# A change to a kernel

A Trainium2 kernel in raw Bass. Each change is traced through the code before it is run; then its result is given, and at the end why.

## The inputs

From the reference program:

~~~python
D_MODEL = 1024
BATCH = 1
SEQ = 512
DEPTH = 2
NORM_EPS = 1e-6
N_BUCKETS = 32
MAX_DISTANCE = 128
N_ATTN_HEADS = 8
SSM_HEADS = 8
SSM_HEAD_DIM = 64
SSM_D_INNER = SSM_HEADS * SSM_HEAD_DIM
SSM_GROUPS = 2
SSM_STATE = 128
SSM_CONV = 4
SSM_CHUNK = 128
SSM_CONV_CH = SSM_D_INNER + 2 * SSM_GROUPS * SSM_STATE
DSA_HEADS = N_ATTN_HEADS
DSA_HEAD_DIM = 64
IDX_HEADS = 4
IDX_DIM = 64
DSA_TOPK = 256
DSA_Q_BLOCK = 128
EVEN_SPLITS = (SSM_D_INNER, SSM_CONV_CH, SSM_HEADS, DSA_HEADS * DSA_HEAD_DIM, DSA_HEAD_DIM, DSA_HEAD_DIM, IDX_HEADS * IDX_DIM, IDX_DIM, IDX_HEADS)
EVEN_COLS = sum(EVEN_SPLITS)
EVEN_MIX = SSM_D_INNER + DSA_HEADS * DSA_HEAD_DIM
NSA_HEADS = N_ATTN_HEADS
NSA_KV_GROUPS = 2
NSA_HEAD_DIM = 128
NSA_KV_DIM = NSA_KV_GROUPS * NSA_HEAD_DIM
CMP_BLOCK = 32
CMP_STRIDE = 16
SEL_BLOCK = 64
SEL_TOPN = 16
WINDOW = 512
NSA_Q_BLOCK = 32
ODD_SPLITS = (NSA_HEADS * NSA_HEAD_DIM,) + (NSA_KV_DIM,) * 6 + (3 * NSA_HEADS,)
ODD_COLS = sum(ODD_SPLITS)
~~~

The reference program's inputs, by name, type and shape:

~~~text
x: float32 [1, 512, 1024]
rel_bias: float32 [32, 8]
attn_norm: float32 [2, 1024]
ffn_norm: float32 [2, 1024]
even_w_in: float32 [1, 1024, 2508]
even_conv_w: float32 [1, 4, 1024]
even_conv_b: float32 [1, 1024]
even_dt_bias: float32 [1, 8]
even_a_log: float32 [1, 8]
even_d_skip: float32 [1, 8]
even_ssm_norm: float32 [1, 512]
even_q_norm: float32 [1, 64]
even_k_norm: float32 [1, 64]
even_w_out: float32 [1, 1024, 1024]
odd_w_in: float32 [1, 1024, 2584]
odd_q_norm: float32 [1, 128]
odd_kc_norm: float32 [1, 128]
odd_ks_norm: float32 [1, 128]
odd_kw_norm: float32 [1, 128]
odd_cmp_pos_k: float32 [1, 32, 128]
odd_cmp_pos_v: float32 [1, 32, 128]
odd_cmp_k_w1: float32 [1, 4096, 128]
odd_cmp_k_w2: float32 [1, 128, 128]
odd_cmp_v_w1: float32 [1, 4096, 128]
odd_cmp_v_w2: float32 [1, 128, 128]
odd_w_out: float32 [1, 1024, 1024]
moe_router_group: float32 [2, 1024, 4]
moe_router_expert: float32 [2, 4, 1024, 8]
moe_w_gate: float32 [2, 32, 1024, 512]
moe_w_up: float32 [2, 32, 1024, 512]
moe_w_down: float32 [2, 32, 512, 1024]
~~~

## The kernel

This version passes the check below. Parts that the changes do not touch are left out, as marked.

~~~python
from contextlib import ExitStack, contextmanager
import numpy as np
import concourse.bass as bass
from concourse import mybir
F32 = mybir.dt.float32
BF16 = mybir.dt.bfloat16
I32 = mybir.dt.int32
ALU = mybir.AluOpType
ACT = mybir.ActivationFunctionType
AX = mybir.AxisListType
P = 128
SEQ, DM = 512, 1024
NT = SEQ // P
KD = DM // P
EPS = 1e-6
NEG = -1e30
CLAMP = 1e20
TAKEN = -3e38
NB, HEADS = 32, 8
BIAS_W = 2 * SEQ
TW = SEQ + P * (NT - 1)
SH, SD, SN, SG = 8, 64, 128, 2
# ... lines 23 to 40 left out
OG, OD = 2, 128
# ... lines 42 to 49 left out
MG, EPG = 4, 8
NE = MG * EPG
FF = 512
NA = 2 * SEQ
CAP = 64
AWAY = 1000
NX = (NA - 1) // (CAP + 1)
NBLK = NE + NX
ROWS = NBLK * CAP
NR = MG + NE
FH = FF // 2
EW = 2 * KD * FF + (FF // P) * DM
RING = 3
TRIPS = NE // RING
MORE = SEQ // CAP - 1
O_RING = 0
O_X = RING * EW
O_HT = O_X + NT * DM
O_ROWS = O_HT + KD * SEQ
# ... lines 69 to 85 left out
class Chain:
    def __init__(self, eng, sem):
        self.eng, self.sem, self.n, self.term = eng, sem, 0, None
# ... lines 89 to 95 left out
    def loose(self, ins):
        self.n += 1
        ins.then_inc(self.sem, 1)
# ... lines 99 to 117 left out
def past(name):
    return COUNTS_ON[name][1] if name in COUNTS_ON else 0
# ... lines 120 to 122 left out
    def sb(self, name, shape, dt=F32):
        return self.ctx.enter_context(self.nc.sbuf_tensor(name, shape, dt))
# ... lines 125 to 129 left out
def bcast_rows(ap, n, parts=P):
    return bass.AP(ap.tensor, ap.offset, [[0, parts], [1, n]])
def split(ap, *dims):
    names = "abcd"[:len(dims)]
    return ap.rearrange(f"p ({' '.join(names)}) -> p {' '.join(names)}", **dict(zip(names, dims)))
def build(nc, ins, out):
    ctx = ExitStack()
    with ctx:
        ctx.enter_context(nc.allow_non_contiguous_dma(reason="small parameters, channels onto partitions"))
        env = Env(nc, ctx)
        sb, S = env.sb, env.s
        dram = lambda name, shape: nc.dram_tensor(name, shape, F32, kind="Internal").ap()
        arena = sb("arena", [P, ARENA])
        bank = [ctx.enter_context(nc.psum_tensor(f"bank{n}", [P, 512], F32)) for n in range(8)]
        def at(off, *dims):
            n = int(np.prod(dims))
            return split(arena[:, off:off + n], *dims) if len(dims) > 1 else arena[:, off:off + n]
        bias_row_d = dram("bias_row_d", [HEADS, BIAS_W])
        y_d = [dram(f"y_d{n}", [2 * NA, 512]) for n in range(2)]
        ident = sb("ident", [P, P])
# ... lines 150 to 154 left out
        score_base = sb("score_base", [P, SEQ])
        minus1 = sb("minus1", [P, 3])
        nhalf = sb("nhalf", [P, 36])
# ... lines 158 to 164 left out
        gain = sb("gain", [P, DM])
        ss = sb("ss", [P, NT])
        rstd = sb("rstd", [P, NT])
        def half_of(ap):
            return ap.bitcast(BF16)
        HB = DM // 2
# ... lines 171 to 186 stand in the diff
            for i in range(NT):
                x_ready(act, i)
                nc.scalar.activation(rows[:, i, :], xt[:, i, :], ACT.Square,
# ... lines 190 to 201 stand in the diff
            nc.vector.scalar_tensor_tensor(rows[:, i, :], xt[:, i, :], rstd[:, i:i + 1], gain[:], ALU.mult,
                                           ALU.mult).then_inc(S("norm_row"), 1)
# ... lines 204 to 206 left out
        def turn_pe(pe, tag, src, ready, then=None):
            for i in range(NT + 1):
# ... lines 209 to 213 left out
                for half in range(2):
                    if i >= 2:
                        pe.wait_ge(S(f"turn_out{half}"), NT * TURN[tag] + i - 1)
# ... lines 217 to 219 left out
                    mm.then_inc(S("turned"), 1)
                if then and i >= 1:
                    then(i - 1)
        def turn_evac(eng, tag, dst, i, half):
            eng.wait_ge(S("turned"), 2 * NT * TURN[tag] + 2 * i + half + 1)
            d = dst[:, 4 * half:4 * half + 4, i * P:(i + 1) * P]
            b = split(bank[(2 * i + half) % 4][:, :], 4, P)
            ins_ = nc.vector.tensor_copy(d, b) if half else nc.scalar.activation(d, b, ACT.Copy)
            ins_.then_inc(S(f"turn_out{half}"), 1)
        def turned(eng, tag):
            eng.wait_ge(S("turn_out0"), NT * (TURN[tag] + 1))
            eng.wait_ge(S("turn_out1"), NT * (TURN[tag] + 1))
        TILE_PAIRS = ((0, NT - 1), tuple(range(1, NT - 1)))
        TILES = [i for pair in TILE_PAIRS for i in pair]
        score_bank = [bank[0], bank[1], bank[6], bank[7]]
        class Attention:
# ... lines 236 to 290 left out
            def turn(self, pe, u):
                if u["n"] - 2 in self.by_n:
                    self.copied(pe, self.by_n[u["n"] - 2])
                b = bank[2 + u["n"] % 2]
                if "m" in u:
                    pe.wait_ge(self.sem("ex"), u["a"] + 1)
                    for kt, w in self.tiles(u):
                        mm = nc.tensor.transpose(b[0:w, kt * P:(kt + 1) * P],
                                                 self.p[:, u["a"] % 4, kt * P:kt * P + w], ident[:])
                else:
                    self.finished(pe, u["needs"])
                    if u["ready"]:
                        pe.wait_ge(*u["ready"])
                    for k in range(4):
                        mm = nc.tensor.transpose(b[:, k * P:(k + 1) * P], u["src"][:, k * P:(k + 1) * P], ident[:])
                mm.then_inc(self.sem("tr"), 1)
# ... lines 307 to 328 left out
            def copy_out(self, eng, u):
                eng.wait_ge(self.sem("tr"), u["n"] + 1)
                b = bank[2 + u["n"] % 2]
                if "m" in u:
                    if u["a"] - 2 >= self.base["a"]:
                        eng.wait_ge(self.sem("pv"), u["a"] - 1)
                    w, nk = min(P, u["L"]), len(self.tiles(u))
                    d, s_ = self.pT[0:w, u["a"] % 2, 0:nk, :], split(b[0:w, 0:nk * P], nk, P)
                else:
                    d, s_ = u["dst"], split(b[:, :], 4, P)
                ins_ = nc.scalar.activation(d, s_, ACT.Copy) if u["copy"] == "act" else nc.vector.tensor_copy(d, s_)
                ins_.then_inc(self.sem(f"copied_{u['copy']}"), 1)
            def act(self, act):
                for t in range(len(self.all) + 2):
                    if t >= 2 and self.all[t - 2]["copy"] == "act":
                        self.copy_out(act, self.all[t - 2])
                    if t < len(self.seq) and "m" in self.seq[t]:
# ... lines 346 to 350 left out
                        nc.scalar.activation(p, p, ACT.Exp, bias=self.negm[:, u["a"] % 4:u["a"] % 4 + 1], scale=-1.0,
                                             accum_out=self.sums[:, u["m"] % 4, u["b"]:u["b"] + 1]).then_inc(self.sem("ex"), 1)
            def dve(self, dve, link):
                N = len(self.seq)
                for t in range(N + 5):
                    if t < N and "m" in self.seq[t]:
# ... lines 357 to 361 left out
                        ins_ = nc.vector.tensor_tensor_reduce(
                            out=self.p[:, u["a"] % 4, 0:L], in0=score_bank[u["a"] % 4][:, 0:L], in1=u["bias"],
                            scale=-1.0, scalar=3e38, op0=ALU.add, op1=ALU.min, accum_out=negm)
                        if u.get("clamp"):
                            link(ins_)
                            ins_ = nc.vector.tensor_scalar(negm, negm, CLAMP, None, ALU.min)
                        ins_.then_inc(self.sem("lg"), 1)
# ... lines 369 to 378 left out
            def pool(self, pool):
                for u in self.seq:
                    if u.get("b") == self.NB - 1:
# ... lines 382 to 392 stand in the diff
            nt = f"m{L}n"
            att.scored(pe, att.after["a"] - 1)
            def project(half, i):
# ... lines 396 to 400 left out
                if n >= 4:
                    pe.wait_ge(S(f"{tag}_add"), past(f"{tag}_add") + n - 3)
                for k in range(KD):
# ... lines 404 to 464 stand in the diff
            for half in range(2):
                for i in range(NT):
                    n = half * NT + i
                    dve.wait_ge(S(f"{tag}_mm"), past(f"{tag}_mm") + n + 1)
# ... lines 469 to 504 stand in the diff
        xtok = at(e0, NT, DI)
        btok = at(e0 + NT * DI, NT, SG * SN)
# ... lines 507 to 542 left out
        relb = sb("relb", [NB + 1, HEADS])
        conv_w = sb("conv_w", [P, TAPS, CT])
        conv_b = sb("conv_b", [P, CT])
# ... lines 546 to 554 stand in the diff
        EV_CHUNKS = [[(C_IQ, EVEN_COLS - C_IQ)], [(C_XBC, 512)], [(C_XBC + 512, 512)], [(C_Z, DI)], [(C_Q, HEADS * HD)]]
        W_TOK = IH * ID + ID
# ... lines 557 to 568 left out
        def even_sp(sp):
            for i in range(NT):
                sp.dma_start(xt[:, i, :], ins["x"][0, i * P:(i + 1) * P, :]).then_inc(S("x_in"), 16)
            sp.dma_start(gain[:], bcast_rows(ins["attn_norm"][0, :], DM)).then_inc(S("gain_in"), 16)
# ... lines 573 to 577 left out
            sp.dma_start(relb[0:NB, :], ins["rel_bias"]).then_inc(S("table_in"), 16)
            sp.dma_start(table[0:NB + 1, :], ins["bucket_table"]).then_inc(S("table_in"), 16)
            load_chunk(sp, 1, EV_CHUNKS, w_in, ew, "ep", CHUNK_JOBS)
            sp.dma_start(conv_b[:], ins["even_conv_b"][0].rearrange("(c p) -> p c", p=P)).then_inc(S("par_in"), 16)
# ... lines 582 to 879 left out
        def even_pool(pool):
# ... lines 881 to 914 left out
            for c in range(CT):
                pool.wait_ge(S("taps"), TAPS * (c + 1))
                for k in range(1, TAPS):
                    ins_ = g_.tensor_tensor(xbcS[:, c, :], xbcS[:, c, :], tap[c % 2][:, k - 1, :], ALU.add)
# ... lines 919 to 939 left out
        def even_dve(dve, link):
# ... lines 941 to 974 left out
            v_.tensor_tensor(to_end[:], alast[:], acum[:], ALU.subtract).then_inc(S("acum"), 1)
# ... lines 976 to 991 left out
            def ssm_row(i):
                dve.wait_ge(S("y_rstd"), i + 1)
                for g in range(SG):
                    cs = slice(g * 256, (g + 1) * 256)
                    ins_ = v_.scalar_tensor_tensor(rows_m[:, 0, i, cs], y_t[:, cs], ssg[:, g:g + 1], ssm_gain[:, cs],
# ... lines 997 to 1059 left out
        def mix_turn(tile, half, src, dst, needs, copy, ready=None):
# ... lines 1061 to 1097 left out
        assert o0 <= O_OW and 6 * SEQ <= 2 * OG * CB * NC
        ow = [at(O_OW + n * KD * 512, KD, 512) for n in range(3)]
# ... lines 1100 to 1106 stand in the diff
        qk_gain = sb("qk_gain", [P, 4])
        posT = sb("posT", [P, 2, CB])
# ... lines 1109 to 1115 left out
        def odd_sp(sp):
            sp.wait_ge(S("m_x"), 2 * NT)
            for n, name in enumerate(("odd_cmp_k_w1", "odd_cmp_v_w1")):
                sp.dma_start(cw1[n], ins[name][0].rearrange("(r d) h -> d r h", d=OD)).then_inc(S(f"cw1_in{n}"), 16)
            for n, name in enumerate(("odd_q_norm", "odd_ks_norm", "odd_kw_norm", "odd_kc_norm")):
                sp.dma_start(qk_gain[:, n:n + 1], ins[name][0].rearrange("(p c) -> p c", c=1)).then_inc(S("opar_in"), 16)
            for n, name in enumerate(("odd_cmp_pos_k", "odd_cmp_pos_v")):
                sp.dma_start(posT[:, n, :], ins[name][0].rearrange("r d -> d r")).then_inc(S("opar_in"), 16)
            for n, name in enumerate(("odd_cmp_k_w2", "odd_cmp_v_w2")):
                sp.dma_start(cw2[:, n, :], ins[name][0]).then_inc(S("opar_in"), 16)
# ... lines 1126 to 1130 left out
            sp.dma_start(o_wo[1], ins["odd_w_out"][0, :, 512:1024].rearrange("(k p) c -> p k c", p=P)).then_inc(S("oo_w1"), 16)
# ... lines 1132 to 1282 left out
        def odd_dve(dve, link):
            v_ = nc.vector
            norm_turns(dve, "n2")
            for i in range(NT):
                dve.wait_ge(S("op_ev"), past("op_ev") + K_K + i + 1)
                for q in range(2):
                    k_ = krows[:, q, i, :]
                    link(v_.tensor_tensor(ojunk, k_, k_, ALU.mult))
                    ins_ = v_.tensor_reduce(oss[:, i, HEADS + 2 * q:HEADS + 2 * q + 2], split(ojunk, OG, OD), AX.X, ALU.add)
# ... lines 1292 to 1339 left out
        def odd_weigh(a, pool, u):
# ... lines 1341 to 1343 left out
            nc.gpsimd.tensor_tensor(c_, c_, minus1[:], ALU.pow).then_inc(S("recip"), 1)
# ... lines 1345 to 1364 left out
        odd_att = Attention("oa", O_ORDER, odd_branches,
                            {**{18 + n: [odd_turn(TILES[n // 2], n % 2)] for n in range(4)},
                             26: [odd_turn(TILES[2], 0)], 27: [odd_turn(TILES[3], 0)],
# ... lines 1368 to 1390 stand in the diff
        oh_g = at(r0, NT, MG); r0 += NT * MG
        es = at(r0, NT, EPG); r0 += NT * EPG
        oh_e = at(r0, 2, NT, EPG); r0 += 2 * NT * EPG
# ... lines 1394 to 1425 stand in the diff
        def down_weights(sp, t, layer, e, u):
            src = ins["moe_w_down"][layer, bass.ds(e, 1)].rearrange("e (h p j) d -> p (e h) (j d)", h=2, j=2)
            sp.dma_start(wd[u].rearrange("p (h j) d -> p h (j d)", h=2), src).then_inc(S(f"{t}_wd{u}"), 16)
        def weights(sp, t, layer, e, u):
            for h in range(2):
                half_weights(sp, t, layer, e, u, h)
            down_weights(sp, t, layer, e, u)
# ... lines 1433 to 1445 stand in the diff
        def turn_rows():
            for j in range(4):
                mm = nc.tensor.transpose(bank[0][:, j * P:(j + 1) * P], xe[:, j::4], ident[:])
# ... lines 1449 to 1482 left out
        def ones_for(dve, t, c, e):
            dve.wait_ge(S(f"{t}_picked"), c + 1)
            pick_ones(e).then_inc(S(f"{t}_ones"), 1)
# ... lines 1486 to 1491 left out
        def picked(pe, t, c):
            pick_begin(pe, t, c)
            pick_end(pe, t, c)
# ... lines 1495 to 1512 left out
        def down(pe, t, c, cu, u):
# ... lines 1514 to 1535 left out
        def per_expert(eng, L, body, first=None):
# ... lines 1537 to 1549 left out
        def fence(eng, t, L):
            eng.wait_ge(S(f"{t}_yfree"), NE * (L + 1) + RING)
        def further(eng, t, layer, body, first=None, last=None, none=None):
            eng.wait_ge(S("m_routed"), past("m_routed") + layer + 1)
# ... lines 1554 to 1572 left out
            eng.nop()
        def moe_sp(sp, L, mixed, prev_norm, att):
# ... lines 1575 to 1580 stand in the diff
                             ins["moe_router_expert"][L, g].rearrange("(k p) e -> p k e", p=P)).then_inc(S(f"{t}_rw"), 16)
            att.done(sp)
# ... lines 1583 to 1591 stand in the diff
                sp.wait_ge(S(f"{t}_gu"), c + 1 + L * NE)
# ... lines 1593 to 1599 stand in the diff
                next_weights(u, u)
            with sp.Fori(1, TRIPS - 1) as it:
                for u in range(RING):
# ... lines 1603 to 1607 left out
            def body(j):
                sp.wait_ge(S(f"{x}_step"), j * X_STEPS + 1)
                e = sp.value_load(more_i[0:1, bass.ds(j + 1, 1)], min_val=0, max_val=NE - 1)
# ... lines 1611 to 1617 stand in the diff
            pe.sem_inc(S(f"{x}_step"), 1)
            if L == 0:
                pe.sem_inc(S(f"{t}_dn"), 1)
                pe.sem_inc(S(f"{t}_hturn"), 1)
                pe.sem_inc(S(f"{t}_xturn"), 1)
                pe.sem_inc(S(f"{t}_picked"), 1)
            pe.wait_ge(S(f"{t}_oh"), past("m_oh") + L + 1)
            for i in range(NT):
                for j in range(i + 1):
                    mm = nc.tensor.matmul(bank[5][:, i * NE:(i + 1) * NE], (tri_strict if j == i else onesb)[:], oh_sum[:, j, :],
                                          start=(j == 0), stop=(j == i))
# ... lines 1629 to 1638 stand in the diff
                for n in range(2 * NT):
                    mm = nc.tensor.matmul(bank[5][:, 0:NE], flat(is_slot[:, n]), named[:, n, :],
                                          start=(n == 0), stop=(n == 2 * NT - 1))
                mm.then_inc(S(f"{t}_slots"), 1)
            def body(e, c, cu, u, after):
# ... lines 1644 to 1649 left out
                if after >= 2:
                    pick_begin(pe, t, c + 2)
# ... lines 1652 to 1657 stand in the diff
                x_step(pe, x, j, X_ONES)
                pick_rows()
# ... lines 1660 to 1676 left out
        def moe_act(act, L):
            t, x = "m", f"mx{L}"
            if L == 0:
                act.sem_inc(S(f"{t}_xT"), 1)
# ... lines 1681 to 1692 stand in the diff
                    rows_out(act, t, c + 1)
                if after >= 1:
# ... lines 1695 to 1700 stand in the diff
                x_step(act, x, j, X_SLOTS)
                copy_picked().then_inc(S(f"{x}_step"), 1)
# ... lines 1703 to 1707 left out
                nc.scalar.activation(yb[:, 0, :], bank[3][:, :], ACT.Copy).then_inc(S(f"{x}_step"), 1)
            further(act, t, L, more, last=lambda n: wait_apart(act, (S(f"{x}_step"), n * X_STEPS + 1)),
                    none=lambda: fence(act, t, L))
            for i in range(NT):
# ... lines 1712 to 1718 stand in the diff
                scatter_y(t, L, e % RING, e)
                pool.wait_ge(S(f"{t}_yout"), 16 * (L * NE + e + 1))
                pool.sem_inc(S(f"{t}_yfree"), 1)
            def more(j):
                x_step(pool, x, j, X_COPIED)
                pool.sem_inc(S(f"{x}_copied"), 1)
                scatter_y(x, L, 0, NE)
                pool.wait_ge(S(f"{x}_yout"), 16 * (j + 1))
                pool.sem_inc(S(f"{x}_step"), 1)
            further(pool, t, L, more)
        def moe_dve(dve, L, link):
            t, x = "m", f"mx{L}"
            v_ = nc.vector
# ... lines 1732 to 1739 stand in the diff
            def first_max(vals, n, mx, onehot):
                link(v_.tensor_reduce(mx.unsqueeze(2), vals, AX.X, ALU.max))
                link(v_.tensor_tensor(eqs[:, :, 0:n], vals, bc(mx, n), ALU.is_equal))
                link(v_.scalar_tensor_tensor(cand[:, :, 0:n], eqs[:, :, 0:n], -100.0,
                                             iota32[:, 0:n].unsqueeze(1).broadcast_to((P, NT, n)), ALU.mult, ALU.add))
# ... lines 1745 to 1777 stand in the diff
            link(v_.tensor_reduce(xn.unsqueeze(2), cmp_, AX.X, ALU.add))
# ... lines 1779 to 1784 stand in the diff
                    split(prod.rearrange("p a b -> p (a b)"), 2, NT, NE)[:, k], oh[:, k], place, ALU.mult))
            link(v_.tensor_reduce(pos.unsqueeze(2), prod, AX.X, ALU.add))
# ... lines 1787 to 1796 left out
            for r in range(2):
                ins_ = v_.tensor_tensor(is_slot[:, :, r, :], pos.unsqueeze(2).broadcast_to((P, 2 * NT, CAP)),
# ... lines 1799 to 1804 stand in the diff
            link(v_.tensor_tensor(cmpx, xend.unsqueeze(1).broadcast_to((P, NX, NE)), iota32[:, 0:NX].unsqueeze(2).broadcast_to((P, NX, NE)), ALU.is_le))
            link(v_.tensor_reduce(more_f[:, 1:].unsqueeze(2), cmpx, AX.X, ALU.add))
            link(v_.tensor_copy(more_f[:, 0:1], xend[:, NE - 1:NE]))
            link(v_.tensor_scalar(more_i[:], more_f, float(NE - 1), None, ALU.min))
            dve.sem_inc(S(f"{t}_routed"), 1)
# ... lines 1810 to 1816 left out
            def more(j):
# ... lines 1818 to 1824 left out
                v_.tensor_tensor(pick, x_slot[:, 0:NT, 0, :], x_slot[:, NT:, 0, :], ALU.add).then_inc(S(f"{x}_step"), 1)
# ... lines 1826 to 1899 left out
~~~

## The check

Each version is built for the chip and then run in the instruction-level simulator with its race detector on. The run must end, and the outputs must be finite and agree with the reference within bounds. A version can fail by a data race, a semaphore race, a deadlock, NaN or inf, wrong values, a read of memory that it has not written, or a refusal by the build. The simulator fills memory that was never written with NaN and refuses most reads of bytes that still belong to an earlier tile. The race detector takes semaphore waits and drains, with what follows from them, as order. Queue order serves between TensorE's matmuls and transposes, except in the row-tile case below; on another engine it does not order a compute instruction's write after an earlier compute instruction's read, whatever the distance. It also counts as data races, when nothing orders them, two engines on one PSUM bank and 32-partition quadrant, reads included; two matmuls from different row tiles of one tiling mode into one bank and quadrant; and two Pool instructions in which different Q7 cores both read or both write the same 16 partitions, the cores being counted from each operand's start partition. A wait on an engine's compute instruction covers its earlier compute instructions. Most reads of SBUF or PSUM bytes last written under another tensor's name are refused, padding included.

## Change 1, to the kernel above

~~~diff
--- before.py
+++ after.py
@@ -171,16 +171,17 @@
         spare = [at(O_HT + n * HB, HB) for n in range(8)]
         parts = [[half_of(spare[n]) for n in range(4)],
                  [half_of(spare[4 + n]) for n in range(4)],
-                 [half_of(score_base[:]), half_of(at(O_ROWS, HB)), half_of(gain[:, 0:HB]), half_of(gain[:, HB:DM])]]
+                 [half_of(score_base[:]), half_of(at(O_ROWS, HB)), half_of(at(O_ROWS + HB, HB)), half_of(gain[:, HB:DM])]]
         mT = at(2 * EW + 2 * KD * FF, KD, SEQ)
-        O_ROUTE = 2 * EW + KD * FF
-        rT = at(O_ROUTE, SEQ)
+        O_ROUTE = 3 * EW - DM
+        gcol = sb("gcol", [P, KD])
+        ss1 = sb("ss1", [P, NT])
         router_w = [sb(f"router_w{n}", [P, KD, NR]) for n in range(2)]
         xt = at(O_X, NT, DM)
         hT = at(O_HT, KD, SEQ)
         rows = at(O_ROWS, NT, DM)
         NORM = {"n0": 0, "m0n": 1, "n2": 2, "m1n": 3}
-        TURN = {"n0": 0, "m0n": 1, "n2": 2, "m1n": 3}
+        TURN = {"n0": 0, "n2": 1}
         def rows_ready(eng, tag, tiles):
             eng.wait_ge(S("norm_row"), NT * NORM[tag] + tiles)
         def norm_act(act, tag, x_ready):
@@ -190,12 +191,28 @@
                                      accum_out=ss[:, i:i + 1]).then_inc(S("norm_sq"), 1)
         def norm_pool(pool, tag):
             for i in range(NT):
-                n = NT * NORM[tag] + i + 1
+                n = NT * TURN[tag] + i + 1
                 pool.wait_ge(S("norm_sq"), n)
                 s_ = ss[:, i:i + 1]
                 nc.gpsimd.tensor_scalar(s_, s_, 1.0 / DM, EPS, ALU.mult, ALU.add).then_inc(S("norm_ms"), 1)
                 pool.wait_ge(S("norm_ms"), n)
                 nc.gpsimd.tensor_tensor(rstd[:, i:i + 1], s_, nhalf[:, 0:1], ALU.pow).then_inc(S("norm_rstd"), 1)
+        def mix_pool(pool, L):
+            pool.wait_ge(S("m_rw"), past("m_rw") + 16 * 6 * (L + 1))
+            nc.gpsimd.tensor_tensor(router_w[L][:], router_w[L][:], gcol[:].unsqueeze(2).broadcast_to((P, KD, NR)),
+                                    ALU.mult).then_inc(S("m_rws"), 1)
+            for i in range(NT):
+                pool.wait_ge(S("mix_sq"), NT * (2 * L + 1) + i + 1)
+                s_, n = ss[:, i:i + 1], 2 * (NT * L + i)
+                nc.gpsimd.tensor_tensor(s_, s_, ss1[:, i:i + 1], ALU.add).then_inc(S("mix_ms"), 1)
+                pool.wait_ge(S("mix_ms"), n + 1)
+                nc.gpsimd.tensor_scalar(s_, s_, 1.0 / DM, EPS, ALU.mult, ALU.add).then_inc(S("mix_ms"), 1)
+                pool.wait_ge(S("mix_ms"), n + 2)
+                nc.gpsimd.tensor_tensor(rstd[:, i:i + 1], s_, nhalf[:, 0:1], ALU.pow).then_inc(S("norm_rstd"), 1)
+                if i == 1:
+                    low_part(pool, nc.gpsimd, L, 0)
+            low_part(pool, nc.gpsimd, L, 1)
+            low_part(pool, nc.gpsimd, L, 2)
         def norm_row(dve, tag, i):
             dve.wait_ge(S("norm_rstd"), NT * NORM[tag] + i + 1)
             dve.wait_ge(S("gain_in"), 16 * (NORM[tag] + 1))
@@ -382,11 +399,15 @@
                         pool.wait_ge(self.sem("ex"), u["a"] + 1)
                         self.finished(pool, u["m"] - 4)
                         self.weigh(self, pool, u).then_inc(self.sem("coef"), 1)
-        def route_out(i, n):
-            b, c = (bank[5], 0) if i == NT - 1 else (bank[3], i * P)
-            return b[0:NR, c:c + n * P]
-        def mix_turn_bank(i, half):
-            return bank[(2 * i + half) % 3]
+        MIX_TURNS = [(i, half) for half in range(2) for i in range(NT)]
+        MIX_LAST = 2 * NT - 1
+        def mix_turn_bank(n):
+            return bank[n % 3]
+        def mix_turned(eng, L, n):
+            if n % 2 == 0 or n == MIX_LAST:
+                eng.wait_ge(S("mix_out0"), (NT + 1) * L + (n + 1) // 2 + 1)
+            if n % 2:
+                eng.wait_ge(S("mix_out1"), NT * L + n // 2 + 1)
         def mix_bank(n):
             return bank[4 + (n + 2) % 4]
         def outproj_pe(pe, att, tag, mixT, wo, L):
@@ -404,61 +425,69 @@
                     mm = nc.tensor.matmul(mix_bank(n)[:, :], mixT[:, k, i * P:(i + 1) * P], wo[half][:, k, :],
                                           start=(k == 0), stop=(k == KD - 1))
                 mm.then_inc(S(f"{tag}_mm"), 1)
-            def turn(i):
-                rows_ready(pe, nt, i + 1)
-                for half in range(2):
-                    if 2 * i + half >= 3:
-                        pe.wait_ge(S(f"turn_out{1 - half}"), NT * TURN[nt] + (2 * i + half - 3) // 2 + 1)
-                    for k in range(4):
-                        mm = nc.tensor.transpose(mix_turn_bank(i, half)[:, k * P:(k + 1) * P],
-                                                 rows[:, i, (4 * half + k) * P:(4 * half + k + 1) * P], ident[:])
-                    mm.then_inc(S("turned"), 1)
-            def route(i):
-                if i == 0:
-                    pe.wait_ge(S("m_rw"), past("m_rw") + 16 * 5 * (L + 1))
-                for half in range(2):
-                    pe.wait_ge(S(f"turn_out{half}"), NT * TURN[nt] + i + 1)
-                for k in range(KD):
-                    mm = nc.tensor.matmul(route_out(i, 1), router_w[L][:, k, :], mT[:, k, i * P:(i + 1) * P],
-                                          start=(k == 0), stop=(k == KD - 1))
-                if i >= NT - 2:
+            def turn(n):
+                i, half = MIX_TURNS[n]
+                pe.wait_ge(S(f"{tag}_add"), past(f"{tag}_add") + (NT + i if half else TILES.index(i)) + 1)
+                if n >= 3:
+                    mix_turned(pe, L, n - 3)
+                for k in range(4):
+                    mm = nc.tensor.transpose(mix_turn_bank(n)[:, k * P:(k + 1) * P],
+                                             xt[:, i, (4 * half + k) * P:(4 * half + k + 1) * P], ident[:])
+                mm.then_inc(S("mix_turned"), 1)
+            def route(n):
+                i, half = MIX_TURNS[n]
+                if n == 0:
+                    pe.wait_ge(S("m_rws"), L + 1)
+                mix_turned(pe, L, n)
+                for k in range(4 * half, 4 * half + 4):
+                    mm = nc.tensor.matmul(bank[3][:, i * NR:(i + 1) * NR], mT[:, k, i * P:(i + 1) * P], router_w[L][:, k, :],
+                                          start=(n == 0 and k == 0), stop=(n == MIX_LAST and k == KD - 1))
+                if n == MIX_LAST:
                     mm.then_inc(S("m_rmm"), 1)
             project(0, TILES[0])
             att.tail_turns(pe)
             for i in TILES[1:]:
                 project(0, i)
             project(1, 0)
+            turn(0)
+            turn(1)
             project(1, 1)
-            turn(0)
+            turn(2)
+            turn(3)
+            turn(4)
+            route(0)
+            route(1)
             project(1, 2)
-            turn(1)
-            route(0)
+            route(2)
+            route(3)
+            turn(5)
+            route(4)
+            turn(6)
+            route(5)
             project(1, 3)
-            turn(2)
-            route(1)
-            route(2)
-            turn(3)
-            route(3)
-            pe.wait_ge(S("m_rT"), 2 * (L + 1))
-            for i in range(NT):
-                mm = nc.tensor.transpose(bank[4][:, i * NR:(i + 1) * NR], rT[0:NR, i * P:(i + 1) * P], ident[0:NR, 0:NR])
-            mm.then_inc(S("m_lgt"), 1)
+            route(6)
+            turn(7)
+            route(7)
         def outproj_act(act, tag, L):
             nt = f"m{L}n"
-            for i in range(NT):
-                act.wait_ge(S(f"{tag}_add"), past(f"{tag}_add") + NT + i + 1)
-                nc.scalar.activation(rows[:, i, :], xt[:, i, :], ACT.Square,
-                                     accum_out=ss[:, i:i + 1]).then_inc(S("norm_sq"), 1)
-                if i >= 1:
-                    mix_turn_out(act, nt, i - 1, 0)
+            def squares(half, i, n):
+                act.wait_ge(S(f"{tag}_add"), past(f"{tag}_add") + n + 1)
+                cs = slice(half * 512, (half + 1) * 512)
+                nc.scalar.activation(rows[:, i, cs], xt[:, i, cs], ACT.Square,
+                                     accum_out=(ss, ss1)[half][:, i:i + 1]).then_inc(S("mix_sq"), 1)
+            def high_part(i):
                 rows_ready(act, nt, i + 1)
                 nc.scalar.activation(parts[0][i], rows[:, i, :], ACT.Copy).then_inc(S("m_hi"), 1)
+            for n, i in enumerate(TILES):
+                squares(0, i, n)
+            for i in range(NT):
+                squares(1, i, NT + i)
+                mix_turn_out(act, True, L, 2 * i if i < NT - 1 else MIX_LAST)
                 if i >= 1:
                     middle_part(act, L, i - 1)
-            mix_turn_out(act, nt, NT - 1, 0)
-            for n, cols in enumerate((slice(0, 3 * P), slice(3 * P, 4 * P))):
-                act.wait_ge(S("m_rmm"), past("m_rmm") + 2 * L + n + 1)
-                nc.scalar.activation(rT[0:NR, cols], route_out(3 * n, 3 - 2 * n), ACT.Copy).then_inc(S("m_rT"), 1)
+                high_part(i)
+                if i == NT - 2:
+                    mix_turn_out(act, True, L, 2 * (NT - 1))
             middle_part(act, L, NT - 1)
         def outproj_dve(dve, tag, L):
             nt = f"m{L}n"
@@ -469,36 +498,32 @@
                     xs = xt[:, i if half else TILES[i], half * 512:(half + 1) * 512]
                     nc.vector.tensor_tensor(xs, xs, mix_bank(n)[:, :], ALU.add).then_inc(S(f"{tag}_add"), 1)
                     if half == 1:
-                        if i >= 1:
-                            mix_turn_out(dve, nt, i - 1, 1)
-                        norm_row(dve, nt, i)
+                        mix_turn_out(dve, False, L, 2 * i + 1)
                         if i >= 1:
                             rest_part(dve, L, i - 1)
-                        if i == NT - 2:
-                            low_part(dve, L, 0)
-                            low_part(dve, L, 1)
-            mix_turn_out(dve, nt, NT - 1, 1)
-            low_part(dve, L, 2)
-            rest_part(dve, L, NT - 1)
-        def mix_turn_out(eng, nt, i, half):
-            eng.wait_ge(S("turned"), 2 * NT * TURN[nt] + 2 * i + half + 1)
-            d = mT[:, 4 * half:4 * half + 4, i * P:(i + 1) * P]
-            b = split(mix_turn_bank(i, half)[:, :], 4, P)
-            ins_ = nc.vector.tensor_copy(d, b) if half else nc.scalar.activation(d, b, ACT.Copy)
-            ins_.then_inc(S(f"turn_out{half}"), 1)
+                        if i < NT - 1:
+                            norm_row(dve, nt, i)
+        def mix_turn_out(eng, act, L, n):
+            eng.wait_ge(S("mix_turned"), 2 * NT * L + n + 1)
+            i, half = MIX_TURNS[n]
+            ks = (slice(0, 2) if act else slice(2, 4)) if n == MIX_LAST else slice(0, 4)
+            d = mT[:, 4 * half + ks.start:4 * half + ks.stop, i * P:(i + 1) * P]
+            b = split(mix_turn_bank(n)[:, :], 4, P)[:, ks, :]
+            ins_ = nc.scalar.activation(d, b, ACT.Copy) if act else nc.vector.tensor_copy(d, b)
+            ins_.then_inc(S("mix_out0" if act else "mix_out1"), 1)
         def rest_part(dve, L, i):
             dve.wait_ge(S("m_hi"), NT * L + i + 1)
             nc.vector.tensor_tensor(rows[:, i, :], rows[:, i, :], parts[0][i], ALU.subtract).then_inc(S("m_rest"), 1)
         def middle_part(act, L, i):
             act.wait_ge(S("m_rest"), NT * L + i + 1)
             nc.scalar.activation(parts[1][i], rows[:, i, :], ACT.Copy).then_inc(S("m_mid"), 1)
-        def low_part(dve, L, i):
-            dve.wait_ge(S("m_mid"), NT * L + i + 1)
-            if i == 1:
-                dve.wait_ge(S("m_lo"), NT * L + 1)
-            if i >= 2:
-                dve.wait_ge(S("norm_row"), NT * (NORM[f"m{L}n"] + 1))
-            nc.vector.tensor_tensor(parts[2][i], rows[:, i, :], parts[1][i], ALU.subtract).then_inc(S("m_lo"), 1)
+        def low_part(eng, e_, L, i):
+            eng.wait_ge(S("m_mid"), NT * L + i + 1)
+            if i in (1, 2):
+                eng.wait_ge(S("m_lo"), NT * L + 1)
+            if i == NT - 1:
+                eng.wait_ge(S("norm_row"), NT * (NORM[f"m{L}n"] + 1))
+            e_.tensor_tensor(parts[2][i], rows[:, i, :], parts[1][i], ALU.subtract).then_inc(S("m_lo"), 1)
         e0 = O_RING
         T = at(e0, HEADS, TW); e0 += HEADS * TW
         xbcT = at(e0, CT, SEQ + TAPS - 1)
@@ -546,9 +571,8 @@
         dt_bias = sb("dt_bias", [P, SH]); a_log = sb("a_log", [P, SH]); d_skip = sb("d_skip", [P, SH])
         head_gain = sb("head_gain", [P, 2])
         m8 = sb("m8", [P, 8])
-        dt = sb("dt", [P, NT, SH]); dt_e = sb("dt_e", [P, NT, SH]); dA = sb("dA", [P, NT, SH])
-        acum = sb("acum", [P, NT, SH]); eac = sb("eac", [P, NT, SH])
-        alast = sb("alast", [P, NT, SH]); cdecay = sb("cdecay", [P, NT, SH]); to_end = sb("to_end", [P, NT, SH])
+        per_step = sb("per_step", [P, 8 * NT * SH])
+        dt, dt_e, dA, acum, eac, alast, cdecay, to_end = (split(per_step[:, n * NT * SH:(n + 1) * NT * SH], NT, SH) for n in range(8))
         ssq = sb("ssq", [P, NT, HEADS + 1])
         ssg = sb("ssg", [P, 2])
         w_in = ins["even_w_in"][0]
@@ -1100,7 +1124,7 @@
         cw1 = [at(0, CB, OD), at(HEADS * TW, CB, OD)]
         o_wo = [hT, ow[0]]
         o_mixT = at(O_OW + KD * 512, KD, SEQ)
-        gl = sb("gl", [P, NT, 3, HEADS])
+        gl = split(per_step[:, 0:NT * 3 * HEADS], NT, 3, HEADS)
         gT = rows[:, NT - 1, 512:DM]
         gates = sb("gates", [P, NT, HEADS, 3])
         oss = sb("oss", [P, NT, HEADS + 4])
@@ -1368,23 +1392,25 @@
                              "tail": [odd_turn(i, 1) for i in TILES[2:]]},
                             o_work, odd_weigh, odd_finish, before=even_att)
         weight = sb("weight", [P, 2, NT])
+        r_rows = sb("r_rows", [P, 5 * NE])
         more_i = sb("more_i", [P, 1 + NX], I32)
         dest_f = sb("dest_f", [P, 2 * NT])
         blk_rows = sb("blk_rows", [P, CAP])
-        m0 = O_ROWS + HB
+        m0 = O_ROWS + 2 * HB
         pick = split(half_of(at(m0, NT * CAP // 2)), NT, CAP); m0 += NT * CAP // 2
-        xe = at(m0, 512); m0 += 512
+        place = at(m0, NT, NE); m0 += NT * NE
+        xe = gain[:, 0:512]
         xeT = at(m0, 4, P); m0 += 512
         hidT = at(m0, 2, P); m0 += 256
         act_g = at(m0, FH); m0 += FH
         hid = at(m0, FH); m0 += FH
+        O_YB = m0
         yb = at(m0, RING, 512); m0 += RING * 512
-        place = at(m0, NT, NE); m0 += NT * NE
         assert m0 <= O_ROWS + NT * DM
         y_rows = at(O_HT, 2, NT, DM)
         wgu = [at(u * EW, 2, KD, FF) for u in range(RING)]
         wd = [at(u * EW + 2 * KD * FF, FF // P, DM) for u in range(RING)]
-        r0 = O_ROUTE + SEQ
+        r0 = O_ROUTE
         lgt = at(r0, NT, NR); r0 += NT * NR
         cand = at(r0, NT, EPG); r0 += NT * EPG
         eqs = at(r0, NT, EPG); r0 += NT * EPG
@@ -1394,32 +1420,26 @@
         prod = at(r0, 2 * NT, NE); r0 += 2 * NT * NE
         oh = at(r0, 2, NT, NE); r0 += 2 * NT * NE
         oh_sum = split(arena[:, r0:r0 + NT * NE // 2].bitcast(BF16), NT, NE); r0 += NT * NE // 2
-        load = at(r0, NE); r0 += NE
-        xn = at(r0, NE); r0 += NE
-        xend = at(r0, NE); r0 += NE
-        xrow = at(r0, NE); r0 += NE
-        cmp_ = at(r0, NE, MORE); r0 += NE * MORE
-        cmpx = at(r0, NX, NE); r0 += NX * NE
         more_f = at(r0, 1 + NX); r0 += 1 + NX
         small = at(r0, 12, NT); r0 += 12 * NT
         pos = at(r0, 2 * NT); r0 += 2 * NT
         base = at(r0, 2 * NT); r0 += 2 * NT
         xbase = at(r0, 2 * NT); r0 += 2 * NT
         over = at(r0, 2 * NT); r0 += 2 * NT
-        onesr = at(r0, NE); r0 += NE
-        is_slot = at(r0, 2 * NT, 2, CAP); r0 += 2 * NT * P
+        assert r0 <= O_ROUTE + DM
+        load, xn, xend, xrow, onesr = (split(r_rows[:], 5, NE)[:, n] for n in range(5))
+        row_f, no_row = prod[:, 0], prod[:, 1]
+        r0 = O_YB
+        is_slot = at(r0, 2 * NT, 2, CAP)
+        cmpx = at(r0, NX, NE); r0 += 2 * NT * P
         named = at(r0, 2 * NT, NE); r0 += 2 * NT * NE
-        row_f = at(r0, NE); r0 += NE
-        no_row = at(r0, NE); r0 += NE
+        cmp_ = at(r0, NE, MORE); r0 += NE * MORE
+        assert r0 <= O_YB + RING * 512
         x_slot = at(EW, 2 * NT, 2, CAP)
         x_row_f, x_no_row = at(EW + 1024, 1), at(EW + 1025, 1)
-        assert r0 <= O_ROUTE + KD * FF
         def one_half(sp, t, layer, e, u, n, h):
             src = ins[("moe_w_gate", "moe_w_up")[n]][layer, bass.ds(e, 1), h * 512:(h + 1) * 512].rearrange("e (p j) f -> p e (j f)", j=4)
             sp.dma_start(wgu[u][:, n, 4 * h:4 * h + 4].rearrange("p (e j) f -> p e (j f)", e=1), src).then_inc(S(f"{t}_{('wgu', 'wgv')[h]}{u}"), 16)
-        def one_weight(sp, t, layer, e, u, n):
-            for h in range(2):
-                one_half(sp, t, layer, e, u, n, h)
         def half_weights(sp, t, layer, e, u, h):
             for n in range(2):
                 one_half(sp, t, layer, e, u, n, h)
@@ -1433,13 +1453,15 @@
         def pick_ones(e):
             return nc.vector.tensor_tensor(pick, place[:, :, bass.ds(e, 1)].broadcast_to((P, NT, CAP)),
                                            slots[:].unsqueeze(1).broadcast_to((P, NT, CAP)), ALU.is_equal)
+        def pick_tile(part, i):
+            for h in range(2):
+                mm = nc.tensor.matmul(bank[4][h * CAP:(h + 1) * CAP, :], pick[:, i, :], parts[part][i][:, h * 512:(h + 1) * 512],
+                                      start=(part == 0 and i == 0), stop=(part == 2 and i == NT - 1))
+            return mm
         def pick_rows(passes=range(3)):
             for part in passes:
                 for i in range(NT):
-                    for h in range(2):
-                        mm = nc.tensor.matmul(bank[4][h * CAP:(h + 1) * CAP, :], pick[:, i, :],
-                                              parts[part][i][:, h * 512:(h + 1) * 512],
-                                              start=(part == 0 and i == 0), stop=(part == 2 and i == NT - 1))
+                    mm = pick_tile(part, i)
             return mm
         def copy_picked():
             return nc.scalar.activation(xe, bank[4][:, :], ACT.Copy)
@@ -1575,6 +1597,9 @@
             t, x = "m", f"mx{L}"
             rows_ready(sp, prev_norm, NT)
             sp.dma_start(gain[:], bcast_rows(ins["ffn_norm"][L, :], DM)).then_inc(S("gain_in"), 16)
+            if L:
+                sp.wait_ge(S("m_rws"), L)
+            sp.dma_start(gcol[:], ins["ffn_norm"][L].rearrange("(k p) -> p k", p=P)).then_inc(S(f"{t}_rw"), 16)
             sp.dma_start(router_w[L][:, :, 0:MG], ins["moe_router_group"][L].rearrange("(k p) g -> p k g", p=P)).then_inc(S(f"{t}_rw"), 16)
             for g in range(MG):
                 sp.dma_start(router_w[L][:, :, MG + g * EPG:MG + (g + 1) * EPG],
@@ -1583,9 +1608,12 @@
             for u in range(2):
                 weights(sp, t, L, u, u)
             sp.wait_ge(S(f"{mixed}_add"), past(f"{mixed}_add") + 2 * NT)
-            one_weight(sp, t, L, 2, 2, 0)
-            sp.wait_ge(S("m_rmm"), past("m_rmm") + 2 * (L + 1))
-            down_weights(sp, t, L, 2, 2)
+            for h in range(2):
+                half_weights(sp, t, L, 2, 2, h)
+            sp.wait_ge(S("m_rmm"), past("m_rmm") + L + 1)
+            down = ins["moe_w_down"][L, 2].rearrange("(h p j) d -> h p j d", h=2, j=2)
+            sp.dma_start(wd[2][:, 0:2, :], down[0]).then_inc(S(f"{t}_wd2"), 16)
+            sp.dma_start(wd[2][:, 2, :], down[1][:, 0]).then_inc(S("m_wdq"), 16)
             def next_weights(c, u):
                 sp.wait_ge(S(f"{t}_guh"), c + 1 + L * NE)
                 half_weights(sp, t, L, c + RING, u, 0)
@@ -1593,7 +1621,7 @@
                 half_weights(sp, t, L, c + RING, u, 1)
                 if u == 0 and isinstance(c, int) and c == 0:
                     sp.wait_ge(S(f"{t}_routed"), past("m_routed") + L + 1)
-                    one_weight(sp, t, L, 2, 2, 1)
+                    sp.dma_start(wd[2][:, 3, :], down[1][:, 1]).then_inc(S("m_wdq"), 16)
                 sp.wait_ge(S(f"{t}_dn"), c + 2 + L * NE)
                 down_weights(sp, t, L, c + RING, u)
             for u in range(RING):
@@ -1611,7 +1639,7 @@
                 weights(sp, x, L, e, 0)
             further(sp, t, L, body, last=lambda n: wait_apart(sp, (S(f"{x}_step"), n * X_STEPS + 1)))
             if L == 0:
-                sp.wait_ge(S(f"{t}_picked"), NE + 1)
+                sp.wait_ge(S(f"{t}_xturn"), NE + 1)
                 sp.dma_start(gain[:], bcast_rows(ins["attn_norm"][1, :], DM)).then_inc(S("gain_in"), 16)
         def moe_pe(pe, L):
             t, x = "m", f"mx{L}"
@@ -1629,10 +1657,13 @@
             for j in range(NT):
                 mm = nc.tensor.matmul(bank[6][:, 0:NE], onesb[:], oh_sum[:, j, :], start=(j == 0), stop=(j == NT - 1))
             mm.then_inc(S(f"{t}_cnt"), 1)
-            pe.wait_ge(S(f"{t}_hi"), NT * (L + 1))
-            pe.wait_ge(S(f"{t}_mid"), NT * (L + 1))
-            pe.wait_ge(S(f"{t}_lo"), NT * (L + 1))
-            picked(pe, t, L * NE)
+            pe.wait_ge(S(f"{t}_ones"), L * NE + 1)
+            pe.wait_ge(S(f"{t}_rows"), L * NE + 1)
+            for part, made in enumerate(("m_hi", "m_mid", "m_lo")):
+                for i in range(NT):
+                    pe.wait_ge(S(made), NT * L + (i + 1 if part < 2 else max(i + 1, NT - 1)))
+                    mm = pick_tile(part, i)
+            mm.then_inc(S(f"{t}_picked"), 1)
             x_turn(pe, t, L * NE)
             def slot_names():
                 pe.wait_ge(S(f"{t}_named"), L + 1)
@@ -1652,6 +1683,8 @@
                 hid_turn(pe, t, c)
                 if after >= 2:
                     pick_end(pe, t, c + 2)
+                if isinstance(c, int) and c == L * NE + 2:
+                    pe.wait_ge(S("m_wdq"), 32 * (L + 1))
                 down(pe, t, c, cu, u)
             per_expert(pe, L, body)
             def more(j):
@@ -1681,12 +1714,11 @@
                 act.sem_inc(S(f"{t}_y"), 1)
                 act.sem_inc(S(f"{t}_rows"), 1)
                 act.sem_inc(S(f"{t}_yfree"), RING)
-            act.wait_ge(S(f"{t}_d"), 2 * L + 1)
-            nc.scalar.activation(small[:, 0:4, :], small[:, 0:4, :], ACT.Exp).then_inc(S(f"{t}_exp"), 1)
-            act.wait_ge(S(f"{t}_d"), 2 * L + 2)
-            nc.scalar.activation(small[:, 8, :], small[:, 8, :], ACT.Exp).then_inc(S(f"{t}_exp"), 1)
             rows_out(act, t, L * NE)
             x_out(act, t, L * NE)
+            act.wait_ge(S(f"{t}_d"), L + 1)
+            nc.scalar.activation(small[:, 0:4, :], small[:, 0:4, :], ACT.Exp)
+            nc.scalar.activation(small[:, 8, :], small[:, 8, :], ACT.Exp).then_inc(S(f"{t}_exp"), 1)
             def body(e, c, cu, u, after):
                 silu(act, t, c)
                 if isinstance(c, int) and c == L * NE:
@@ -1695,6 +1727,8 @@
                     x_out(act, t, c + 1)
                 if after >= 2:
                     rows_out(act, t, c + 2)
+                if isinstance(c, int) and c == L * NE:
+                    act.wait_ge(S(f"{t}_routed"), past("m_routed") + L + 1)
                 y_out(act, t, c, u)
             per_expert(act, L, body)
             def more(j):
@@ -1712,7 +1746,7 @@
                 act.dma_start(y_rows[:, :, i, :], y_d[L].rearrange("(t k h) c -> t k (h c)", k=2, h=2)[i * P:(i + 1) * P]).then_inc(S(f"{t}_yin{i}"), 16)
         def moe_pool(pool, L):
             t, x = "m", f"mx{L}"
-            norm_pool(pool, f"m{L}n")
+            mix_pool(pool, L)
             pool.wait_ge(S(f"{t}_slot_rows"), L + 1)
             for e in range(NE):
                 pool.wait_ge(S(f"{t}_y"), L * NE + e + 2)
@@ -1732,8 +1766,9 @@
             if L == 0:
                 dve.sem_inc(S(f"{t}_hid"), 1)
                 dve.sem_inc(S(f"{t}_hT"), 1)
-            dve.wait_ge(S("m_lgt"), L + 1)
-            link(v_.tensor_copy(lgt, split(bank[4][:, 0:NT * NR], NT, NR)))
+            dve.wait_ge(S("norm_rstd"), NT * (NORM[f"m{L}n"] + 1))
+            dve.wait_ge(S("m_rmm"), past("m_rmm") + L + 1)
+            link(v_.tensor_tensor(lgt, split(bank[3][:, 0:NT * NR], NT, NR), rstd[:].unsqueeze(2).broadcast_to((P, NT, NR)), ALU.mult))
             gl_, el_ = lgt[:, :, 0:MG], lgt[:, :, MG:].rearrange("p i (g e) -> p i g e", g=MG)
             def bc(ap, n):
                 return ap.unsqueeze(2).broadcast_to((P, NT, n))
@@ -1745,33 +1780,30 @@
                 link(v_.tensor_reduce(small[:, 11, :].unsqueeze(2), cand[:, :, 0:n], AX.X, ALU.min))
                 link(v_.tensor_tensor(onehot, cand[:, :, 0:n], bc(small[:, 11, :], n), ALU.is_equal))
             first_max(gl_, MG, small[:, 4, :], oh_g)
-            v_.tensor_tensor(small[:, 0:4, :].rearrange("p g i -> p i g"), gl_, bc(small[:, 4, :], MG), ALU.subtract).then_inc(S(f"{t}_d"), 1)
             pg = prod[:, 0:NT, :].rearrange("p i (e g) -> p i e g", g=MG)
             link(v_.tensor_tensor(pg, el_.rearrange("p i g e -> p i e g"), oh_g.unsqueeze(2).broadcast_to((P, NT, EPG, MG)), ALU.mult))
             link(v_.tensor_reduce(es.unsqueeze(3), pg, AX.X, ALU.add))
             first_max(es, EPG, small[:, 5, :], oh_e[:, 0])
             link(v_.scalar_tensor_tensor(es, oh_e[:, 0], NEG, es, ALU.mult, ALU.add))
             first_max(es, EPG, small[:, 6, :], oh_e[:, 1])
-            v_.tensor_tensor(small[:, 8, :], small[:, 6, :], small[:, 5, :], ALU.subtract).then_inc(S(f"{t}_d"), 1)
-            for k in range(2):
-                ins_ = v_.tensor_tensor(oh[:, k].rearrange("p i (g e) -> p i g e", g=MG), oh_g.unsqueeze(3).broadcast_to((P, NT, MG, EPG)),
-                                        oh_e[:, k].unsqueeze(2).broadcast_to((P, NT, MG, EPG)), ALU.mult)
-                link(ins_)
-            v_.tensor_tensor(oh_sum, oh[:, 0], oh[:, 1], ALU.add).then_inc(S(f"{t}_oh"), 1)
-            low_part(dve, L, NT - 1)
+            by_expert = lambda ap: ap.unsqueeze(2).broadcast_to((P, NT, MG, EPG))
+            by_group = oh_g.unsqueeze(3).broadcast_to((P, NT, MG, EPG))
+            link(v_.tensor_tensor(es, oh_e[:, 0], oh_e[:, 1], ALU.add))
+            v_.tensor_tensor(oh_sum.rearrange("p i (g e) -> p i g e", g=MG), by_group, by_expert(es), ALU.mult).then_inc(S(f"{t}_oh"), 1)
+            norm_row(dve, f"m{L}n", NT - 1)
             dve.wait_ge(S(f"{t}_oh"), past("m_oh") + L + 1)
-            dve.wait_ge(S("m_lo"), NT * (L + 1))
+            dve.wait_ge(S("m_lo"), NT * L + 2)
             dve.wait_ge(S(f"{t}_cnt"), past("m_cnt") + L + 1)
             link(v_.scalar_tensor_tensor(place, oh_sum, -float(AWAY), split(bank[5][:, 0:NT * NE], NT, NE), ALU.mult, ALU.add))
-            for e in range(2):
-                ones_for(dve, t, L * NE + e, e)
-            dve.wait_ge(S(f"{t}_exp"), 2 * L + 1)
-            link(v_.tensor_reduce(small[:, 7, :].unsqueeze(2), small[:, 0:4, :].rearrange("p g i -> p i g"), AX.X, ALU.add))
-            dve.wait_ge(S(f"{t}_exp"), 2 * L + 2)
-            link(v_.tensor_scalar(small[:, 9, :], small[:, 8, :], 1.0, None, ALU.add))
-            link(v_.tensor_tensor(small[:, 9, :], small[:, 9, :], small[:, 7, :], ALU.mult))
-            link(v_.reciprocal(weight[:, 0, :], small[:, 9, :]))
-            link(v_.tensor_tensor(weight[:, 1, :], weight[:, 0, :], small[:, 8, :], ALU.mult))
+            ones_for(dve, t, L * NE, 0)
+            rest_part(dve, L, NT - 1)
+            link.loose(v_.tensor_tensor(small[:, 0:4, :].rearrange("p g i -> p i g"), gl_, bc(small[:, 4, :], MG), ALU.subtract))
+            link(v_.tensor_tensor(small[:, 8, :], small[:, 6, :], small[:, 5, :], ALU.subtract))
+            dve.sem_inc(S(f"{t}_d"), 1)
+            for k in range(2):
+                link.loose(v_.tensor_tensor(oh[:, k].rearrange("p i (g e) -> p i g e", g=MG), by_group, by_expert(oh_e[:, k]), ALU.mult))
+            low_part(dve, nc.vector, L, NT - 1)
+            dve.wait_ge(S("m_lo"), NT * (L + 1))
             link.loose(v_.memset(onesr, 1.0))
             link(v_.tensor_copy(load, bank[6][:, 0:NE]))
             link(v_.tensor_tensor(cmp_, load.unsqueeze(2).broadcast_to((P, NE, MORE)), more_at[:].unsqueeze(1).broadcast_to((P, NE, MORE)), ALU.is_gt))
@@ -1779,6 +1811,7 @@
             link(v_.tensor_tensor_scan(xend, onesr, xn, 0.0, ALU.mult, ALU.add))
             link(v_.tensor_tensor(xrow, xend, xn, ALU.subtract))
             link(v_.tensor_scalar(xrow, xrow, float(CAP), float(CAP * NE - CAP + AWAY), ALU.mult, ALU.add))
+            ones_for(dve, t, L * NE + 1, 1)
             ohf = oh.rearrange("p k i e -> p (k i) e")
             for k in range(2):
                 (link if k else link.loose)(v_.tensor_tensor(
@@ -1799,6 +1832,12 @@
                                         slots[:].unsqueeze(1).broadcast_to((P, 2 * NT, CAP)), ALU.is_equal)
                 if r:
                     ins_.then_inc(S(f"{t}_named"), 1)
+            dve.wait_ge(S(f"{t}_exp"), L + 1)
+            link(v_.tensor_reduce(small[:, 7, :].unsqueeze(2), small[:, 0:4, :].rearrange("p g i -> p i g"), AX.X, ALU.add))
+            link(v_.tensor_scalar(small[:, 9, :], small[:, 8, :], 1.0, None, ALU.add))
+            link(v_.tensor_tensor(small[:, 9, :], small[:, 9, :], small[:, 7, :], ALU.mult))
+            link(v_.reciprocal(weight[:, 0, :], small[:, 9, :]))
+            link(v_.tensor_tensor(weight[:, 1, :], weight[:, 0, :], small[:, 8, :], ALU.mult))
             rows_of_slots(dve, link, slot_row[:, 0:NE], bank[5][:, 0:NE], row_f, no_row,
                           (S(f"{t}_slots"), L + 1)).then_inc(S(f"{t}_slot_rows"), 1)
             dve.wait_ge(S(f"{t}_slot_rows"), L + 1)
~~~

### Trace

1. Inventory, in diff order.
 - `parts[2][2]` moves to `at(O_ROWS + HB, HB)`; `O_ROUTE = 3 * EW - DM`; `rT` goes; `gcol`, `ss1` are new; `TURN` keeps n0 and n2.
 - `mix_pool`: scales `router_w`, sums the two square halves, makes `rstd`, and runs low parts 0, 1, 2 on Pool.
 - `MIX_TURNS`, `mix_turned`: semaphores mix_out0 (Activation), mix_out1 (Vector); PE turns `xt` through banks 0 to 2 and routes into bank 3.
 - `outproj_act`, `outproj_dve`, `mix_turn_out`, `low_part`: new order and engines.
 - `per_step` holds eight arrays and `gl`; the routing scratch is repacked; `xe` moves to `gain[:, 0:512]`.
 - `pick_tile`; SP loads of `gcol` and `wd[2]` (m_wdq); PE picks part by part.
 - `moe_act`, `moe_dve`: exponentials later, logits scaled by `rstd`, low part 3 on Vector.

2. Addresses. EW = 12288, O_X = 36864, O_HT = 40960, O_ROWS = 45056, O_ROUTE = 35840. Routing scratch: 144+32+32+16+32+64+256+256+64+16+48+32 = 992, within 1024. It covers exactly `wd[2][:, 3]` and `mT` blocks 6 and 7. `lgt` is written after m_rmm, which ends the `mT` reads. `wd[2][:, 3]` is loaded after `routed`. PE waits m_wdq 32*(L+1), both DMAs' full count, before the first use at c = L*NE+2.

3. Second area. m0 = 46080: pick to 46208, place to 46336, xeT 46848, hidT 47104, act_g 47360, hid 47616, yb 49152, the exact end. is_slot to 48640, named 48896, cmp_ 49120. Activation waits `routed` before its first `y_out`, so is_slot and cmpx are finished with. place and pick lie in rows tile 1; Vector waits m_lo 4L+2, which means low parts 0 and 1 are complete. This closes.

4. Can `xe` in gain collide? norm_row(3) reads gain; low part 3 waits norm_row 4*(NORM+1), and the first pick ends after it, so the copy into `xe` follows. The reload for L = 0 waits xturn 33, and after further trips the SP `last` wait. Closed.

5. Arithmetic. (x·rstd·g)·W equals rstd·(x·(g·W)); `gcol` and `router_w` both use `(k p) -> p k`. Bank 3 has start only on the first matmul of the whole group. Per the Trainium skill's PSUM page, later matmuls find their columns' bits clear and overwrite, then accumulate; tiles have disjoint columns of 36. Correct.

6. Do the turns deadlock? TILES = 0, 3, 1, 2. Activation copies n = 0, 2, 4, 6, 7, counts 1 to 5 of mix_out0; `(n+1)//2+1` gives 1, 2, 3, 4, 5. Vector copies 1, 3, 5, 7, counts 1 to 4. Trip i = 0: turn(1) needs add 3, before project(1,0)'s add. Trip i = 2: turn(5) needs add 6 and copy 2; turn(6) needs add 7 and copy 3. Last: turn(7) needs add 8 and copy 4. Pool's low part 0 needs m_mid 1, from Activation's middle_part(0), which waits for Vector's rest_part(0) at i = 1; norm_row(1) needs rstd 2, made before that low part. High part 3 waits norm_row(3), which Vector issues after routing without needing Activation's later work. No cycle.

7. Early squares: `squares(0, i, n)` now writes rows' first halves after add 1, while tail turns may still be reading. Where `rows_m` and the odd sources live is in left-out lines, so this stays undecided.

8. The down DMA: row h*256+2p+j goes to `wd[:, 2h+j]`; `down[0]` fills 0 and 1, `down[1][:, 0]` block 2, `down[1][:, 1]` block 3. Same layout as `down_weights`.

9. m_lo had one incrementing engine and now has two: `low_part(pool, nc.gpsimd, L, 0)`, then 1 and 2 on Pool, and `low_part(dve, nc.vector, L, NT - 1)` on Vector. PE waits `NT * L + (i + 1 if part < 2 else max(i + 1, NT - 1))`, so for part 2 the values are 4L+3, 4L+3, 4L+3, 4L+4. Can the third increment be Vector's instead of Pool's low part 2?

10. Vector before low part 3: m_lo 4L+2 (Pool 0 and 1), m_cnt (PE), m_picked (PE, 4-deep history only), m_hi 4L+4 (Activation), then inside `low_part` m_mid 4L+4 (Activation) and norm_row. `if i in (1, 2)` skips the m_lo wait for 3. Activation's middle_part(3) waits m_rest 4L+4 from Vector alone. norm_rstd 4(NORM+1) comes from Pool before low part 1. Nothing follows Pool's low part 2.

11. Pool's low part 2 waits m_mid 4L+3 and m_lo 4L+1, nothing from Vector's low part 3. The two increments are therefore unordered both ways. For L = 0, value 3 is met by {0, 1, 2} or by {0, 1, 3}. In the second case PE goes on to read `parts[2][2]` at 45568 while Pool may still be writing it; the wait for 4 comes only at i = 3, after that read. In likely timing Pool comes first, since Vector has more to do, but no wait enforces it.

12. Other m_lo waits: 4L+1 can only be Pool 0, 4L+2 only Pool 0 and 1 (Vector's own comes after it), 4L+4 is the total. Only 4L+3 is ambiguous. The other new counters have one engine each, or are waited at their total.

13. Weighing: space, arithmetic and the turn schedule hold. The fault met first is PE's wait for m_lo 4L+3, which increments from Pool and Vector can meet in either combination, with a read of `parts[2][2]` behind it. A detector that judges waits by which increments can meet them should report this as a semaphore race in layer 0; if it judged only memory, the same place would be a data race. The undecided early squares are the lesser risk.

Verdict before the run: it fails with a semaphore race (chance of passing: 21 in 100).

### Result

The version failed with a data race.

~~~text
PsumBankConflict: PSUM bank conflict (core 0): Activation READ(bank1) and the earlier DVE READ(bank1) both use PSUM bank 1, partitions 0-31, and nothing orders them: the earlier instruction is DVE instruction #306 and engine Activation is only synchronized with DVE instructions through #305.
Prior Instruction I-7484 : DVE TensorCopy wait:S[mix_turned]>=8 out=[dt.float32@arena_set+36224:[[49152, 128], [512, 2], [1, 128]]] in=[dt.float32@bank1_set+256:[[512, 128], [1, 256]]]  update:S[mix_out1]++1
Current Instruction I-4947 : ACT Activation wait:S[mix_turned]>=8 out=[dt.float32@arena_set+35200:[[49152, 128], [512, 2], [1, 128]]] in=[dt.float32@bank1_set:[[512, 128], [1, 256]], 0, 1, 0] func=ActivationFunctionType.Copy  update:S[mix_out0]++1
~~~

## Trying a fix

The message says that Activation (I-4947) and DVE (I-7484) both read bank 1, partitions 0-31, unordered. Both wait only for mix_turned >= 8. Turn 7 is MIX_LAST and 7 % 3 = 1; `ks` gives its first two blocks to Activation and its last two to Vector, out of one bank. Disjoint columns do not help, as reads by two engines count per bank and quadrant. The `ks` line set this off. A repair must separate the banks or order the copies. Sending blocks 2 and 3 to bank 2 keeps the shared copy: `route(5)` has already waited for Vector's copy of turn 5 there. No other printed turn is shared by two engines. The m_lo ambiguity of steps 9 to 11 still stands behind this fault, and a Vector wait closes it too.

~~~diff
--- before.py
+++ after.py
@@ -402,6 +402,6 @@
         MIX_TURNS = [(i, half) for half in range(2) for i in range(NT)]
         MIX_LAST = 2 * NT - 1
-        def mix_turn_bank(n):
-            return bank[n % 3]
+        def mix_turn_bank(n, k):
+            return bank[2 if n == MIX_LAST and k >= 2 else n % 3]
         def mix_turned(eng, L, n):
             if n % 2 == 0 or n == MIX_LAST:
@@ -432,5 +432,5 @@
                     mix_turned(pe, L, n - 3)
                 for k in range(4):
-                    mm = nc.tensor.transpose(mix_turn_bank(n)[:, k * P:(k + 1) * P],
+                    mm = nc.tensor.transpose(mix_turn_bank(n, k)[:, k * P:(k + 1) * P],
                                              xt[:, i, (4 * half + k) * P:(4 * half + k + 1) * P], ident[:])
                 mm.then_inc(S("mix_turned"), 1)
@@ -509,5 +509,5 @@
             ks = (slice(0, 2) if act else slice(2, 4)) if n == MIX_LAST else slice(0, 4)
             d = mT[:, 4 * half + ks.start:4 * half + ks.stop, i * P:(i + 1) * P]
-            b = split(mix_turn_bank(n)[:, :], 4, P)[:, ks, :]
+            b = split(mix_turn_bank(n, ks.start)[:, :], 4, P)[:, ks, :]
             ins_ = nc.scalar.activation(d, b, ACT.Copy) if act else nc.vector.tensor_copy(d, b)
             ins_.then_inc(S("mix_out0" if act else "mix_out1"), 1)
@@ -1803,4 +1803,5 @@
             for k in range(2):
                 link.loose(v_.tensor_tensor(oh[:, k].rearrange("p i (g e) -> p i g e", g=MG), by_group, by_expert(oh_e[:, k]), ALU.mult))
+            dve.wait_ge(S("m_lo"), NT * L + NT - 1)
             low_part(dve, nc.vector, L, NT - 1)
             dve.wait_ge(S("m_lo"), NT * (L + 1))
~~~

Activation now reads bank 1 and Vector bank 2 for turn 7. PE reuses bank 2 after mix_out1 has counted turn 5, and `route(7)` waits for both copies. Vector's third low part now follows Pool's three, so m_lo 4L+3 has one meaning; Pool's third needs only m_mid 4L+3 and m_lo 4L+1, so no cycle arises. The early squares and left-out users of the moved areas remain the main risk. Chance of passing: 62 in 100.

The patched version passed the check.

The pass confirms that two banks settle the message's fault: Activation and Vector still copy half of turn 7 each, now unordered but apart. Making one copy wait for the other would also do, at the cost of that overlap. The `m_lo` wait was not tested alone; it gives up running Vector's low part 3 beside Pool's low part 2. The explanation of the patch speaks of "Vector's third low part": Vector makes only one low part in a layer, number 3, the fourth of the four, and that is the one which now follows Pool's three. Separate banks or an order are also not the only repairs: one engine could copy the whole of turn 7, as in the code before the change, if the waits on `mix_out0` and `mix_out1` are adapted. The patched version was not run on a chip.

## Why change 1 failed

The check's rule decides the case: two engines on one bank and 32-partition quadrant need an order between them, reads included, whatever the columns. Before the change, each turn's bank was copied by one engine only.

The Trainium skill's PSUM page settles the chip: overlapping ScalarE and VectorE reads of one bank and quadrant raise `PSUM_COLLISION`, and colliding readers mostly get wrong data, disjoint columns included. Both reads wait for the same count and nothing else orders them, so they may overlap on a chip (not run).

The trace in hindsight. Step 6 went wrong. It wrote "Activation copies n = 0, 2, 4, 6, 7" and "Vector copies 1, 3, 5, 7", so it had both engines on turn 7, but tested only deadlock and counts. It never worked out the bank for both readers, nor compared their waits, which are both `2 * NT * L + n + 1`. Step 1 had noted banks 0 to 2, and the check names reads as conflicts, so `ks` and `mix_turn_bank(n)` showed the failure before the run. Step 13's claim that the turn schedule holds is therefore false.

Steps 9 to 11 found a different weakness: Pool's low part 2 and Vector's low part 3 can each supply `m_lo` 4L+3. It stands in the printed code, but no run showed it as a failure. It comes later than the turns, so step 13 was wrong to call it the fault met first. The patched version removes it with a wait of Vector on Pool's three parts. Step 10's "4-deep history" for `m_picked` has no basis in the printed lines; in layer 0 the first wait is met by `pe.sem_inc`.

To carry over. When a change splits the evacuation of one PSUM tile between two engines, compute the bank and the 32-partition quadrants of each half; if the halves share a quadrant of one bank, find what orders the two reads, since different columns are not enough. The same holds for any two accesses by different engines, reads or writes.
